# A change to a kernel

A Trainium2 kernel in raw Bass. Each change is traced through the code before it is run; then its result is given, and at the end why.

## The inputs

From the reference program:

~~~python
D_MODEL = 1024
BATCH = 1
SEQ = 512
DEPTH = 1
ATTN_HEADS = 8
HEAD_DIM = 64
ATTN_WIDTH = ATTN_HEADS * HEAD_DIM
CONV_GROUPS = 8
CONV_CH = D_MODEL - ATTN_WIDTH
MIX_WIDTH = ATTN_WIDTH + CONV_CH
IN_COLS = 3 * ATTN_WIDTH + 2 * CONV_CH
CONV_KERNEL = 31
MOBA_BLOCK = 256
MOBA_TOPK = 3
Q_CHUNK = 128
NUM_BUCKETS = 32
MAX_DISTANCE = 128
D_FF = -(-8 * D_MODEL // (3 * 256)) * 256
RMS_EPS = 1e-6
LN_EPS = 1e-5
NEG_INF = -1e30
ATTN_SCALE = HEAD_DIM ** -0.5
DEPTH_2 = 2
ROT_DIM = HEAD_DIM // 4
ROPE_THETA = 500000.0
Q_BLOCK = 128
EPS = 1e-6
FOX_HEADS = D_MODEL // (2 * HEAD_DIM)
FOX_WIDTH = FOX_HEADS * HEAD_DIM
FOX_FGATE_BIAS = 3.0
DIFF_V_DIM = 2 * HEAD_DIM
DIFF_HEADS = D_MODEL // (2 * DIFF_V_DIM)
DIFF_WIDTH = DIFF_HEADS * DIFF_V_DIM
DSA_HEADS = D_MODEL // (2 * HEAD_DIM)
DSA_NOPE = HEAD_DIM - ROT_DIM
DSA_WIDTH = DSA_HEADS * HEAD_DIM
DSA_KV_RANK = 128
IDX_HEADS = 4
IDX_DIM = 64
IDX_TOPK_MAX = 256
SB_HEADS = D_MODEL // (2 * HEAD_DIM)
D_FF_2 = 2816
def setup_inputs(seed=0):
    out = dict(first_inputs(seed))
    for name, value in second_inputs(seed + 1).items():
        if name != "x":
            out[name + "_2"] = value
    return out
def setup_inputs(seed=0):
    import zlib
    import numpy as np
    out = dict(_drawn_inputs(seed))
    spreads = {}
    factors = {'mix_norm_g': 3.44,
     'conv_ln_g': 2.782,
     'ffn_norm_g': 3.068,
     'ffn_norm_2': 2.965,
     'final_norm_2': 8.077,
     'ev_fgate_b_2': 26.624,
     'ev_subln_2': 4.281,
     'od_kv_norm_2': 8.0,
     'ffn_conv_b_2': 2.908}
    for name, (base, spread) in spreads.items():
        noise = np.random.default_rng([zlib.crc32(name.encode()), seed]).standard_normal(out[name].shape)
        drawn = base * np.exp(spread * noise) if base else spread * noise
        out[name] = __import__('jax').numpy.asarray(drawn.astype(out[name].dtype))
    for name, factor in factors.items():
        out[name] = (out[name] * factor).astype(out[name].dtype)
    return out
~~~

## The kernel

This version passes the check below. Parts that the changes do not touch are left out, as marked.

~~~python
from contextlib import ExitStack
import math
import numpy as np
import concourse.bass as bass
from concourse import mybir
F32 = mybir.dt.float32
F32R = mybir.dt.float32r
BF16 = mybir.dt.bfloat16
I32 = mybir.dt.int32
ALU = mybir.AluOpType
ACT = mybir.ActivationFunctionType
AX = mybir.AxisListType
P = 128
S = 512
D = 1024
DC = D // P
HD = 64
HEADS = 8
FF = 2816
FC = FF // P
QT = S // P
TAPS = 31
PADL = TAPS - 1
RANK = 128
IDXH = 4
# ... lines 26 to 57 left out
FILL, LOWS = {}, {}
_f = _l = 0
for _name, _h, _k in FILLS:
    FILL[_name], LOWS[_name] = _f, _l
# ... lines 62 to 67 left out
def bank_free():
    free = {}
    for name, k in PHASES:
        for j in range(4 if name.startswith("down") else k):
# ... lines 72 to 74 left out
            elif name == "in1":
                free[o] = ("glu", j + 1) if j < 4 else ("qkv", j - 3)
            elif name in ("in2", "in3"):
# ... lines 78 to 84 left out
def plan_units():
    units, n, m, k = {1: [], 2: [], 3: []}, 0, 0, 0
    for group, (t, kind, p) in enumerate((t, kind, p) for t, kind in KINDS for p in range(4)):
        m = 0 if p == 0 else m
        for qt in range(QT):
            u = Unit()
            u.t, u.kind, u.p, u.qt, u.w = t, kind, p, qt, P * (qt + 1)
            u.n, u.m, u.group, u.first, u.last = n, m, group, qt == 0, qt == QT - 1
            n, m, k = n + 1, m + 1, k + (kind != "sb")
# ... lines 94 to 96 left out
KINDS = ((1, "moba"), (2, "fox"), (2, "diff"), (3, "sb"), (3, "dsa"))
# ... lines 98 to 101 left out
SEMS = (
    "consts", "x_in", "x_in2", "pos_in", "bias_in", "rows_out", "bias_out", "fg_out", "nc_in",
    "whi", "wlo", "slab",
    "sq", "sums", "root", "rstd", "u",
    "ahi", "alo", "x",
    "acc", "afree", "evg", "ev",
    "lin", "fconv", "fstep", "silu", "h", "hhi", "hlo",
    "pad", "glu_g", "glu", "taps", "ln_sum", "ln_act", "ln_dve", "brow_mm", "brow_ev", "masks",
# ... lines 110 to 117 stand in the diff
def build(nc, weights, vectors, x_in, positions, bias_rows, buckets, uk, uv,
          squares, ramp, out):
    ctx = ExitStack()
    decay_dram = nc.dram_tensor("decay_rows_scratch", (HEADS, S), F32, kind="Internal").ap()
    rows_dram = nc.dram_tensor("bias_rows_scratch", (HEADS, 640), F32, kind="Internal").ap()
    with ctx:
        def sb(name, shape, dt=F32):
            return ctx.enter_context(nc.sbuf_tensor(name, shape, dt))
        sb("to_kilobyte", [P, 224])
        xT = sb("xT", [P, DC, S])
        a_hi = sb("a_hi", [P, DC, S], F32R)
        a_lo = sb("a_lo", [P, DC, S], F32R)
        raw = sb("raw", [P, 2, 2048])
        w_hi = sb("w_hi", [P, 2, 2048], F32R)
        w_lo = sb("w_lo", [P, 2, 2048], F32R)
        tmp = sb("tmp", [P, 6, S])
        cosT = sb("cosT", [P, S])
        sinT = sb("sinT", [P, S])
        vec = sb("vec", [P, NCOL])
        sq_f = sb("sq_f", [P, 3, P])
        causal = sb("causal", [P, 520], BF16)
        ident_b = sb("ident_b", [P, P], BF16)
        small = sb("small", [P, 16])
        stat = sb("stat", [P, 8, 4])
        sb("to_kilobyte2", [P, 208])
        ones, ident, rotm = sq_f[:, 0, :], sq_f[:, 1, :], sq_f[:, 2, :]
# ... lines 144 to 146 left out
        def area(*wanted):
            with ExitStack() as here:
                return [here.enter_context(nc.sbuf_tensor(n, s, d)) for n, s, d in wanted]
        h_hi, h_lo = area(("h_hi", [P, FC, S], F32R), ("h_lo", [P, FC, S], F32R))
        common = [("ring", [P, 8, S], F32), ("pT", [P, 4, S], F32)]
        ring1, pT1, qk1, v1, bias_t, cu, cacc, brow, bb, oh = area(
            *[(n + "1", s, d) for n, s, d in common],
            ("qk1", [P, 8, S], F32), ("v1", [P, QT, 512], F32), ("bias_t", [P, HEADS, S], F32),
            ("cu", [P, 4, PADL + S], F32), ("cacc", [P, 4, S], F32), ("brow", [HEADS, 640], F32),
            ("bb", [33, HEADS], F32), ("oh", [33, 640], F32))
        ring2, pT2, qk2, v2, ncb, cq_t = area(
# ... lines 158 to 168 stand in the diff
        PT = {1: pT1, 2: pT2, 3: pT3}
        QK = {1: qk1, 2: qk2, 3: qk3}
# ... lines 171 to 176 stand in the diff
            return RING[u.t][:, (2 * u.n + lane) % 8, 0:u.w]
        def lane_scores(u, lane):
            return ps[:, 2 * (u.n % 2) + lane, 0:u.w]
        def lanes_of(u):
            return (0,) if u.kind == "diff" else (0, 1)
        sem = {name: ctx.enter_context(nc.semaphore("s_" + name)) for name in SEMS}
# ... lines 183 to 204 left out
        def _(pool):
            def wait(name, value):
                pool.wait_ge(sem[name], value)
            pool.dma_start(ring1[:, 0:2, :].rearrange("p a b -> p (a b)")[:, 0:520], ramp
                           ).then_inc(sem["pos_in"], 16)
            pool.dma_start(tmp[:, 4, :].bitcast(I32), positions.to_broadcast([P, S])).then_inc(sem["pos_in"], 16)
# ... lines 211 to 215 left out
            for h in range(HEADS):
                mirrored = bass.AP(tensor=rows_dram.tensor, offset=h * 640, ap=[[1, P], [1, S]])
                pool.dma_start(bias_t[:, h, :], mirrored).then_inc(sem["bias_out"], 16)
            def add_squares(k):
                for c in range(1, DC):
# ... lines 221 to 223 left out
                    nc.gpsimd.tensor_tensor(tmp[:, 3, :], tmp[:, 0, :] if c == 1 else tmp[:, 3, :],
                                            tmp[:, c % 2, :], ALU.add).then_inc(sem["acc"], 1)
# ... lines 226 to 229 left out
            for h in range(HEADS):
                row = bass.AP(tensor=decay_dram.tensor, offset=h * S, ap=[[0, P], [1, S]])
# ... lines 232 to 234 left out
            for u in runs_of(2)[0]:
# ... lines 236 to 238 left out
                for lane in range(2):
                    h = 2 * u.p + lane
                    nc.gpsimd.tensor_scalar(tmp[:, a + lane, 0:u.w], ncb[:, h, 0:u.w],
                                            cq_t[:, u.qt, h:h + 1], None, ALU.add).then_inc(sem["age"], 1)
# ... lines 243 to 248 left out
            pool.dma_start(wuk[:, :, :], uk).then_inc(sem["l3_in"], 16)
            pool.dma_start(wuv[:, :], uv).then_inc(sem["l3_in"], 16)
            add_squares(6)
        @block.tensor
        def _(pe):
            def wait(name, value):
                pe.wait_ge(sem[name], value)
# ... lines 256 to 259 left out
            def feature_major(slot, bank, hi, lo, k0, nk, start, stop, fill=None, halves=(0, 1), at=0):
                for k in range(nk):
                    if fill is not None:
                        fill(k0 + k)
                    for half in halves:
                        c = (at + k) * 256 + half * P
                        wh, wl = w_hi[:, slot, c:c + P], w_lo[:, slot, c:c + P]
                        dst = ps[:, bank + half, :]
                        pe.matmul(dst, wh, hi[:, k0 + k, :], start=start and k == 0, stop=False)
                        pe.matmul(dst, wh, lo[:, k0 + k, :], start=False, stop=False)
                        last = pe.matmul(dst, wl, hi[:, k0 + k, :], start=False,
                                         stop=stop and k == nk - 1)
                return last
            def token_major(slot, bank):
                for t in range(QT):
                    dst = ps[:, bank + t // 2, (t % 2) * 256:(t % 2) * 256 + 256]
                    for k in range(DC):
# ... lines 277 to 280 left out
                        last = pe.matmul(dst, al, w_hi[:, slot, c:c + 256], start=False, stop=k == DC - 1)
# ... lines 282 to 284 left out
            def project(name, j, fill=None, halves=(0, 1), tokens=False):
                n, o = BASE[name] + j, PAIR[name] + j
                slab_waits(n, o)
                bank = 2 * (o % 2)
                if tokens:
                    last = token_major(n % 2, bank)
                else:
                    last = feature_major(n % 2, bank, a_hi, a_lo, 0, DC, True, True, fill, halves)
                last.then_inc(sem["slab"], 1)
# ... lines 294 to 296 left out
            def last_out(name):
                n, o = BASE[name] + 3, PAIR[name] + 3
                slab_waits(n, o)
                for k in range(DC):
                    last = feature_major(n % 2, 2 * (o % 2), a_hi, a_lo, k, 1, k == 0, k == DC - 1, at=k)
                    last.then_inc(sem["afree" if k < DC - 1 else "slab"], 1)
# ... lines 303 to 306 left out
            def out_half(name, j, k0, fill=lambda k: None):
# ... lines 308 to 310 left out
                for k in range(k0, k0 + 4):
                    fill(k)
                    for half in range(2):
                        c = k * 256 + half * P
                        wh, wl = w_hi[:, n % 2, c:c + P], w_lo[:, n % 2, c:c + P]
                        dst = ps[:, 2 * (o % 2) + half, :]
                        pe.matmul(dst, wh, a_hi[:, k, :], start=k == 0, stop=False)
                        pe.matmul(dst, wh, a_lo[:, k, :], start=False, stop=False)
                        last = pe.matmul(dst, wl, a_hi[:, k, :], start=False, stop=k == DC - 1)
                if k0:
                    last.then_inc(sem["slab"], 1)
            def out_proj(name, fill):
                wait("oev", UNITS[int(fill[-1])][-1].group + 1)
                wait("alo", LOWS[fill] + (4 if fill != "att3" else 0))
                for j in range(3):
                    project(name, j)
                last_out(name)
            def ffn_up(name, norm, k):
                project(name, 0, in_fill(norm))
                late_sum(k)
                project(name, 1)
                free, value = BANK_FREE[PAIR[name]]
                with pe.Fori(0, FC // 2 - 1) as i:
                    for j in range(2):
# ... lines 335 to 338 left out
                        feature_major(n % 2, 2 * (o % 2), a_hi, a_lo, 0, DC, True, True
# ... lines 340 to 360 left out
                    wait("rope_t", r - 1)
                pe.matmul(ps[:, BT + r % 2, :], rotm, QK[t][:, chunk, :], start=True,
                          stop=True).then_inc(sem["rot"], 1)
            def scores(u):
# ... lines 365 to 382 stand in the diff
                    for lane in range(2):
                        pe.matmul(lane_scores(u, lane)[:, u.w - P:u.w], ident_b[:, :], causal[:, 385:513],
                                  start=False, stop=True).then_inc(sem["sc"], 1)
            def turn(u):
                for lane in lanes_of(u):
                    diff = u.kind == "diff"
                    wait("pr", 2 * u.n + (2 if diff else lane + 1))
                    if u.n >= 1:
                        wait("pt", 2 * (u.n - 1) + (2 if diff else lane + 1))
                    e = lane_ring(u, lane)
                    for b in range(u.qt + 1):
                        m = pe.transpose(ps[:, BT + lane, b * P:(b + 1) * P], e[:, b * P:(b + 1) * P], ident)
                    m.then_inc(sem["tr"], 2 if diff else 1)
# ... lines 396 to 431 stand in the diff
                    if i + AHEAD < n:
# ... lines 433 to 440 stand in the diff
                        h = run[i - 3].p
                        wait("df_sq", h + 1)
                        if h:
                            wait("df_ln", h)
# ... lines 445 to 449 left out
            for j in range(10):
                project("in1", j, in_fill("norm0") if j == 0 else None, tokens=j >= 8)
# ... lines 452 to 462 left out
            wait("oev", UNITS[1][-1].group + 1)
# ... lines 464 to 471 left out
            project("out1", 2)
# ... lines 473 to 478 left out
            pe.matmul(ps[:, 6, 0:2], sq_f[0:HD, 0, :], small[0:HD, 0:2], start=True,
                      stop=True).then_inc(sem["lam_mm"], 1)
            project("in2", 0, in_fill("norm3"), halves=(0,))
            for j in range(1, 6):
                project("in2", j)
            wait("fg_dve", 4)
            for t in range(QT):
# ... lines 486 to 488 left out
            for j in range(6, 10):
                project("in2", j, tokens=j >= 9)
# ... lines 491 to 493 left out
            for j in range(10, 13):
                project("in2", j, tokens=True)
# ... lines 496 to 498 left out
            for run in runs_of(2):
                attend(run)
# ... lines 501 to 503 left out
            def latent():
                wait("kv_sq", 1)
                pe.matmul(ps[:, 6, :], ones, tmp[:, 2, :], start=True, stop=True).then_inc(sem["kv_sum"], 1)
            def index_logits():
                for b in range(1, QT):
                    for h in range(IDXH):
                        g = (b - 1) * IDXH + h
                        if g >= 2:
                            wait("lg_relu", g - 1)
                        f = slice(HD * (h % 2), HD * (h % 2) + HD)
                        pe.matmul(ps[:, 6 + g % 2, 0:P * (b + 1)], qk3[f, 2 + h // 2, b * P:(b + 1) * P],
                                  qk3[f, 1, 0:P * (b + 1)], start=True, stop=True).then_inc(sem["lg_mm"], 1)
            project("in3", 0, in_fill("norm5"))
            project("in3", 1)
            wait("qkv", QKV["in3"] + 1)
            for t in range(QT):
                m = pe.transpose(ps[:, 7, t * P:(t + 1) * P], qk3[:, 0, t * P:(t + 1) * P], ident)
            m.then_inc(sem["iw_tr"], 1)
            rotate(3, 8, 0)
            rotate(3, 9, 1)
            project("in3", 2, halves=(0,))
# ... lines 525 to 527 left out
            project("in3", 3)
            latent()
            wait("rope", 12)
            wait("kv_root", 1)
            wait("iw_ev", 1)
            index_logits()
            project("in3", 4)
# ... lines 535 to 560 stand in the diff
            ffn_down("down3", 2, 7)
        @block.scalar
        def _(act):
            A = nc.scalar
            def wait(name, value):
                act.wait_ge(sem[name], value)
            def split(n):
# ... lines 568 to 572 left out
                A.copy(w_hi[:, n % 2, :], raw[:, n % 2, :]).then_inc(sem["whi"], 1)
            def squares_of(k, c):
# ... lines 575 to 580 left out
                elif c >= 2:
# ... lines 582 to 589 left out
            def parts(name, a):
                for c in range(DC):
                    wait("u", DC * a + c + 1)
                    A.copy(a_hi[:, c, :], tmp[:, 2 + c % 2, :]).then_inc(sem["ahi"], 1)
# ... lines 594 to 602 left out
            def high(name, k, c):
# ... lines 604 to 608 left out
                A.activation(a_hi[:, c, :], xT[:, c, :], ACT.Copy, scale=col("gain", DC * k + c)
                             ).then_inc(sem["ahi"], 1)
# ... lines 611 to 622 left out
            def ffn_first():
                with act.Fori(0, FC // 2) as i:
                    act.preload_act_table_set("silu_and_others")
                    for j in range(2):
# ... lines 627 to 629 left out
                        A.copy(w_hi[:, n % 2, :], raw[:, n % 2, :]).then_inc(sem["whi"], 1)
# ... lines 631 to 633 left out
                        A.copy(h_hi[:, i * 2 + j, :], tmp[:, 3 + j, :]).then_inc(sem["hhi"], 1)
            def ffn_conv(name, f):
                cols = COL["ffn2" if f == 1 else "ffn3"]
                with act.Fori(0, FC // 2) as i:
                    act.preload_act_table_set("silu_and_others")
                    for j in range(2):
# ... lines 640 to 642 left out
                        A.copy(w_hi[:, n % 2, :], raw[:, n % 2, :]).then_inc(sem["whi"], 1)
# ... lines 644 to 657 left out
                        A.copy(h_hi[:, i * 2 + j, :], tmp[:, 3 + j, :]).then_inc(sem["hhi"], 1)
# ... lines 659 to 665 left out
            def sticks(u):
                for lane in range(2):
# ... lines 668 to 670 left out
                    A.activation(tmp[:, (2 * u.m + lane) % 6, 0:u.w], lane_scores(u, lane), ACT.Sigmoid, scale=-1.0
# ... lines 672 to 674 left out
                for lane in range(2):
                    A.activation(lane_ring(u, lane), lane_scores(u, lane), ACT.Sigmoid).then_inc(sem["taken"], 1)
            def move(u):
                if u.n >= 2:
                    wait("pv", u.n - 1)
                for lane in lanes_of(u):
                    diff = u.kind == "diff"
                    wait("tr", 2 * u.n + (2 if diff else lane + 1))
                    A.copy(PT[u.t][:, (2 * u.n + lane) % 4, 0:u.w], ps[:, BT + lane, 0:u.w]
                           ).then_inc(sem["pt"], 2 if diff else 1)
            def out_chunk(u):
                return (4 if u.kind in ("diff", "sb") else 0) + u.p
            def attend(run):
                n, kind = len(run), run[0].kind
                ends = {i: u for i, u in enumerate(run) if u.last}
                for i in range(-AHEAD, n + 6):
                    a = i + AHEAD
                    if a < n:
                        if kind == "sb":
                            sticks(run[a])
                        else:
# ... lines 696 to 702 stand in the diff
                    if kind == "diff":
                        if i - 2 in ends:
                            u = ends[i - 2]
                            wait("pv", u.n + 1)
                            if u.p:
                                wait("df_sum", u.p)
                            A.activation(tmp[:, 0, :], ps[:, BO + u.group % 2, :], ACT.Square
                                         ).then_inc(sem["df_sq"], 1)
                        if i - 4 in ends:
                            u = ends[i - 4]
# ... lines 713 to 716 left out
                            if u.p:
                                wait("oev", u.group)
                            A.activation(tmp[:, 2, :], tmp[:, 1, :], ACT.Exp, scale=-0.5
                                         ).then_inc(sem["df_root"], 1)
                        if i - 6 in ends:
# ... lines 722 to 738 stand in the diff
            act.wait_ge(sem["consts"], 32)
            wait("rope_dve", 1)
            root(0)
            split(0)
# ... lines 743 to 750 left out
            for j in range(10):
# ... lines 752 to 760 left out
                if j >= 4:
# ... lines 762 to 766 left out
                    else:
                        A.copy(v1[:, :, 256 * (j - 8):256 * (j - 7)], bank.rearrange(
# ... lines 769 to 779 left out
            for c in range(4):
# ... lines 781 to 784 left out
                A.copy(a_hi[:, 4 + c, :], tmp[:, c, :]).then_inc(sem["ahi"], 1)
# ... lines 786 to 806 left out
            for run in runs_of(2):
                attend(run)
# ... lines 809 to 813 left out
            for j in range(11):
                split(BASE["in3"] + j + 2)
                if j == 2:
                    wait("qkv", QKV["in3"] + 3)
                    A.activation(tmp[:, 2, :], ckv[:, :], ACT.Square).then_inc(sem["kv_sq"], 1)
                if j == 3:
                    wait("kv_sum", 1)
                    A.activation(tmp[:, 4, :], ps[:, 6, :], ACT.Sqrt, bias=col("eps"), scale=1.0 / RANK
                                 ).then_inc(sem["kv_root"], 1)
                    for g in range(12):
                        b = 1 + g // IDXH
                        wait("lg_mm", g + 1)
                        if g >= 2:
# ... lines 827 to 840 stand in the diff
            out_phase("down3", 7)
            root(7)
        @block.vector
        def _(dve):
            Vv = nc.vector
            def wait(name, value):
                dve.wait_ge(sem[name], value)
            def split(n):
# ... lines 849 to 851 left out
                Vv.tensor_tensor(w_lo[:, n % 2, :], raw[:, n % 2, :], w_hi[:, n % 2, :].bitcast(F32),
                                 ALU.subtract).then_inc(sem["wlo"], 1)
            def low(c, src, n):
                wait("ahi", n)
                Vv.tensor_tensor(a_lo[:, c, :], src, a_hi[:, c, :].bitcast(F32), ALU.subtract
                                 ).then_inc(sem["alo"], 1)
            def normed(k, name, a):
                wait("rstd", k + 1)
                for c in range(DC + 1):
# ... lines 861 to 866 left out
                    if c:
                        low(c - 1, tmp[:, 2 + (c - 1) % 2, :], FILL[name] + c)
# ... lines 869 to 874 left out
            def out_phase(name):
                per = 3 if name.startswith("down") else 1
                for p in range(4):
                    for t in range(per):
                        n = BASE[name] + per * p + t
                        if t == per - 1:
                            wait("slab", n + 1)
                            bank = 2 * ((PAIR[name] + p) % 2)
                            for half in range(2):
                                c = 2 * p + half
                                Vv.tensor_tensor(xT[:, c, :], xT[:, c, :], ps[:, bank + half, :], ALU.add
                                                 ).then_inc(sem["x"], 1)
                        split(n + 2)
            def low_x(name, k, c):
                wait("ahi", FILL[name] + c + 1)
                Vv.scalar_tensor_tensor(out=a_lo[:, c, :], in0=xT[:, c, :], scalar=col("gain", DC * k + c),
                                        in1=a_hi[:, c, :].bitcast(F32), op0=ALU.mult, op1=ALU.subtract
                                        ).then_inc(sem["alo"], 1)
            def add_x(name, p):
                wait("slab", BASE[name] + p + 1)
                for half in range(2):
                    c = 2 * p + half
                    Vv.tensor_tensor(xT[:, c, :], xT[:, c, :], ps[:, 2 * ((PAIR[name] + p) % 2) + half, :],
                                     ALU.add).then_inc(sem["x"], 1)
# ... lines 899 to 914 left out
            def ffn_first():
                with dve.Fori(0, FC // 2) as i:
                    for j in range(2):
# ... lines 918 to 921 left out
                        Vv.tensor_tensor(w_lo[:, n % 2, :], raw[:, n % 2, :], w_hi[:, n % 2, :].bitcast(F32),
                                         ALU.subtract).then_inc(sem["wlo"], 1)
# ... lines 924 to 931 left out
            def h_low(i, f, j):
                dve.wait_ge(sem["hhi"], i * 2 + (FC * f + j + 1))
                Vv.tensor_tensor(h_lo[:, i * 2 + j, :], tmp[:, 3 + j, :], h_hi[:, i * 2 + j, :].bitcast(F32),
                                 ALU.subtract).then_inc(sem["hlo"], 1)
            def ffn_conv(name, f):
                cols = COL["ffn2" if f == 1 else "ffn3"]
                with dve.Fori(0, FC // 2) as i:
                    for j in range(2):
# ... lines 940 to 946 left out
                        Vv.tensor_tensor(w_lo[:, n % 2, :], raw[:, n % 2, :], w_hi[:, n % 2, :].bitcast(F32),
                                         ALU.subtract).then_inc(sem["wlo"], 1)
                        for tap in (1, 0):
                            for g in (1, 0):
# ... lines 951 to 957 left out
                                step = Vv.scalar_tensor_tensor(out=to, in0=tmp[:, g, 0:S - lag], scalar=w, in1=to,
                                                               op0=ALU.mult, op1=ALU.add)
# ... lines 960 to 973 left out
            def taps(count):
                for _ in range(count):
# ... lines 976 to 979 left out
                    src = cu[:, c, j:j + S]
                    if j == 0:
                        wait("glu", c + 1)
                        Vv.tensor_scalar(cacc[:, c, :], src, col("conv_w", c * TAPS), col("conv_b", c),
                                         ALU.mult, ALU.add).then_inc(sem["taps"], 1)
                    else:
                        wait("taps", latest[c])
                        Vv.scalar_tensor_tensor(out=cacc[:, c, :], in0=src, scalar=col("conv_w", c * TAPS + j),
                                                in1=cacc[:, c, :], op0=ALU.mult, op1=ALU.add
# ... lines 989 to 991 left out
            def move_features(name, j, dst, scale, halves=2):
# ... lines 993 to 995 left out
                Vv.tensor_scalar(dst, ps[:, bank:bank + halves, :], scale, None, ALU.mult
# ... lines 997 to 1003 left out
            def rope(t, r, chunk):
# ... lines 1005 to 1011 left out
                Vv.tensor_tensor(x, x, sc, ALU.add).then_inc(sem["rope"], 1)
            def taken(u):
                if u.n >= 4:
                    wait("tr", 2 * (u.n - 4) + 2)
                for lane in range(2):
                    h = 2 * u.p + lane
                    slot = (2 * u.n + lane) % 8
                    dst, src = lane_ring(u, lane), lane_scores(u, lane)
                    wait("sc", 2 * u.n + lane + 1)
                    if u.kind == "moba":
                        mask = bias_t[:, h, 0:u.w][:, ::-1]
                    elif u.kind == "fox":
                        wait("dec", u.m + 1)
                        mask = tmp[:, (2 * u.m + lane) % 4, 0:u.w]
                    elif u.kind == "diff":
                        mask = causal[:, S - u.w:S]
                    else:
                        mask = selm[:, u.qt, 0:u.w]
                    Vv.tensor_tensor_reduce(out=dst, in0=src, in1=mask, scale=-1.0, scalar=3e38, op0=ALU.add,
                                            op1=ALU.min, accum_out=stat[:, slot, 0:1]).then_inc(sem["taken"], 1)
            def sb_left(u):
                t = [tmp[:, (2 * u.m + lane) % 6, 0:u.w] for lane in range(2)]
                for lane in range(2):
                    wait("sb_act", 2 * u.m + lane + 1)
                    back = t[lane][:, ::-1]
# ... lines 1037 to 1042 left out
            def factors(u):
# ... lines 1044 to 1047 left out
                if u.kind != "diff":
# ... lines 1049 to 1056 left out
                Vv.scalar_tensor_tensor(out=e, in0=e, scalar=stat[:, a, 2:3], in1=e2, op0=ALU.mult,
                                        op1=ALU.add).then_inc(sem["pr"], 2)
            fills = {"att1": 0, "att2": 0, "att3": 0}
            def attend(run, spare=lambda: None):
                n, kind = len(run), run[0].kind
                ends = {i: u for i, u in enumerate(run) if u.last}
                name = f"att{run[0].t}"
                for i in range(-AHEAD, n + 6):
                    a = i + AHEAD
                    if a < n and kind != "sb":
                        taken(run[a])
                    if 0 <= a - 1 < n:
                        if kind == "sb":
                            sb_left(run[a - 1])
                        else:
# ... lines 1072 to 1078 stand in the diff
                        wait("ahi", FILL[name] + fills[name])
                        Vv.tensor_tensor(a_lo[:, c, :], ps[:, BO + u.group % 2, :],
                                         a_hi[:, c, :].bitcast(F32), ALU.subtract).then_inc(sem["oev"], 1)
                    if kind == "diff" and i - 5 in ends:
                        u = ends[i - 5]
                        wait("df_root", u.p + 1)
                        if u.p:
                            wait("alo", LOWS[name] + u.p)
                        Vv.scalar_tensor_tensor(out=tmp[:, 3, :], in0=ps[:, BO + u.group % 2, :],
                                                scalar=small[:, 6:7], in1=tmp[:, 2, :], op0=ALU.mult,
                                                op1=ALU.mult).then_inc(sem["oev"], 1)
                    if kind == "diff" and i - 6 in ends:
# ... lines 1091 to 1108 stand in the diff
                           ).then_inc(sem["masks"], 1)
            Vv.tensor_copy(ident_b[:, :], ident)
            wait("masks", 1)
            Vv.memset(cu[:, :, 0:PADL], 0.0).then_inc(sem["pad"], 1)
            n_rope = 0
# ... lines 1114 to 1124 left out
            rope_step(Vv.tensor_scalar(turns, ang, 1.0 / (2 * math.pi), MAGIC, ALU.mult, ALU.add))
            wait("rope_dve", 3)
            Vv.tensor_scalar(turns, turns, MAGIC, None, ALU.subtract).then_inc(sem["pad"], 1)
            wait("pad", 2)
            for part, value in enumerate(TWO_PI):
                rope_step(Vv.scalar_tensor_tensor(out=ang, in0=turns, scalar=-value, in1=ang,
                                                  op0=ALU.mult, op1=ALU.add))
# ... lines 1132 to 1135 left out
            for j in range(10):
                o = PAIR["in1"] + j
                if j < 4:
                    wait("glu_g", j + 1)
                    Vv.tensor_tensor(cu[:, j, PADL:PADL + S], ps[:, 2 * (o % 2), :], tmp[:, 0, :], ALU.mult
# ... lines 1141 to 1155 left out
            for c in range(4):
                Vv.scalar_tensor_tensor(out=cacc[:, c, :], in0=ps[:, BT, :], scalar=-1.0 / 512,
                                        in1=cacc[:, c, :], op0=ALU.mult, op1=ALU.add).then_inc(sem["ln_dve"], 1)
# ... lines 1159 to 1162 left out
            for c in range(4):
                low(4 + c, tmp[:, c, :], FILL["att1"] + 5 + c)
# ... lines 1165 to 1169 left out
            lam = vec[0:HD, COL["lam"]:COL["lam"] + 4]
            Vv.tensor_tensor(small[0:HD, 0:2], lam[:, 0:2], lam[:, 2:4], ALU.mult).then_inc(sem["lam_dve"], 1)
            wait("lam_act", 1)
            Vv.tensor_tensor(small[:, 4:5], small[:, 3:4], small[:, 2:3], ALU.subtract).then_inc(sem["lam_dve"], 1)
            wait("lam_dve", 2)
            Vv.tensor_scalar(small[:, 5:6], small[:, 4:5], -LAM_INIT, None, ALU.add)
            Vv.tensor_scalar(small[:, 6:7], col("subln"), 1.0 - LAM_INIT, None, ALU.mult).then_inc(sem["lam_dve"], 1)
            wait("lam_dve", 3)
            for j in range(13):
# ... lines 1179 to 1192 left out
                if j == 1:
                    wait("fg_act", 3)
                    Vv.tensor_tensor(fg[:, 2, :], fg[:, 2, :], fg[:, 1, :], ALU.subtract).then_inc(sem["fg_dve"], 1)
# ... lines 1196 to 1215 left out
            def top_rounds(count):
                for _ in range(count):
# ... lines 1218 to 1220 left out
                    for b in range(3):
                        if r:
                            wait("topr", 3 * (r - 1) + b + 1)
                        Vv.max(max8[:, b, :], score[:, b, 0:P * (b + 2)]).then_inc(sem["top8"], 1)
                    for b in range(3):
                        wait("top8", 3 * r + b + 1)
                        Vv.match_replace(score[:, b, 0:P * (b + 2)], max8[:, b, :], score[:, b, 0:P * (b + 2)],
                                         TAKEN).then_inc(sem["topr"], 1)
                    done_top[0] += 1
            def index_scores():
                wait("iw_tr", 1)
                Vv.tensor_scalar(iwq[:, :, :], ps[:, 7, :].rearrange("p (t f) -> p t f", f=P)[:, :, 32:36],
                                 IDXH ** -0.5, None, ALU.mult).then_inc(sem["iw_ev"], 1)
                for b in range(3):
                    Vv.memset(score[:, b, 0:P * (b + 1)], 0.0)
                    Vv.tensor_copy(score[:, b, P * (b + 1):P * (b + 2)], tri_b).then_inc(sem["score"], 1)
            def add_heads():
                wait("iw_ev", 1)
                for g in range(12):
                    b, h = g // IDXH, g % IDXH
                    wait("lg_relu", g + 1)
                    wait("score", 3 + g)
                    dst = score[:, b, 0:P * (b + 2)]
                    Vv.scalar_tensor_tensor(out=dst, in0=tmp[:, g % 2, 0:P * (b + 2)],
                                            scalar=iwq[:, b + 1, h:h + 1], in1=dst, op0=ALU.mult,
                                            op1=ALU.add).then_inc(sem["score"], 1)
            for j in range(11):
                if j == 0:
                    move_features("in3", 0, qk3[:, 0:2, :], 1.0)
                elif j == 1:
                    move_features("in3", 1, qk3[:, 2:4, :], 1.0)
                elif j == 2:
                    move_features("in3", 2, ckv[:, :].unsqueeze(1), 1.0, halves=1)
                elif j < 9:
                    move_features("in3", j, qk3[:, 2 * (j - 3) + 4:2 * (j - 3) + 6, :],
                                  1.0 if j >= 7 else SCALE)
                else:
                    move_tokens("in3", j, v3, 256 * (j - 9))
                split(BASE["in3"] + j + 2)
                if j == 1:
# ... lines 1261 to 1263 left out
                    Vv.tensor_scalar(qk3[:, 0, :], qk3[:, 0, :], col("rope_rows"), None, ALU.mult
                                     ).then_inc(sem["kv_dve"], 1)
# ... lines 1266 to 1269 left out
                if j == 3:
                    wait("kv_root", 1)
                    Vv.reciprocal(tmp[:, 5, :], tmp[:, 4, :]).then_inc(sem["pad"], 1)
                    wait("pad", 3)
                    Vv.scalar_tensor_tensor(out=ckv[:, :], in0=ckv[:, :], scalar=col("kv_norm"),
                                            in1=tmp[:, 5, :], op0=ALU.mult, op1=ALU.mult
                                            ).then_inc(sem["kv_dve"], 1)
                    add_heads()
                if j == 4:
                    rope(3, 12, 4)
                    rope(3, 13, 5)
                if j == 5:
                    rope(3, 14, 6)
# ... lines 1283 to 1288 stand in the diff
            Vv.tensor_copy(selm[:, 0, 0:P], tri_b).then_inc(sem["selm"], 1)
# ... lines 1290 to 1298 stand in the diff
            out_phase("down3")
            normed_residual(7)
def bucket_rows():
    dist = np.arange(640) - 127
# ... lines 1303 to 1315 left out
def slabs(w, columns):
# ... lines 1317 to 1319 left out
    for cols in columns:
        cols = np.concatenate([cols, np.full(256 - len(cols), -1)]).astype(np.int64)
        out.append(w[:, cols].reshape(K // P, P, 256).transpose(1, 0, 2))
    return out
def pack_weights(w_in, w_out, w_gate, w_up, w_down, ev_in, ev_out, od_in, od_out, ffn_in, ffn_out):
# ... lines 1325 to 1349 left out
    ckv, ckr, ciq, ciw, cik, sq = 512, 640, 656, 912, 916, 980
    res += slabs(od_in, [
        np.concatenate([r(ckr, 16), none(16), r(ciw, 4), none(28), r(ckr, 16), none(48), r(cik, 64), r(cik, 64)]),
        r(ciq, 256), r(ckv, 128), r(0, 256), r(256, 256)] + [r(sq + 256 * j, 256) for j in range(6)])
# ... lines 1354 to 1356 left out
    return np.stack(res).reshape(len(res), P, 2048)
def pack_vectors(gains, conv_w, conv_b, ln_g, ln_b, ffn_w, ffn_b, subln, kv_norm, fgate_b, lams):
# ... lines 1359 to 1361 left out
    put("gain", np.concatenate([g.reshape(DC, P).T for g in gains], axis=1))
    put("conv_w", conv_w.T.reshape(4, P, TAPS).transpose(1, 0, 2).reshape(P, 4 * TAPS))
    for name, a in (("conv_b", conv_b), ("ln_g", ln_g), ("ln_b", ln_b)):
        put(name, a.reshape(4, P).T)
    for layer, name in enumerate(("ffn2", "ffn3")):
        both = np.concatenate([ffn_w[layer], ffn_b[layer][None]], axis=0)
        put(name, both.reshape(4, 2, FC, P).transpose(3, 2, 1, 0).reshape(P, FC * 8))
    put("subln", subln.reshape(P, 1))
    put("kv_norm", kv_norm.reshape(P, 1))
    put("fgate_b", fgate_b.reshape(HEADS, 1))
    put("lam", np.stack(lams, axis=1))
    row = np.arange(P) % HD
# ... lines 1374 to 1379 left out
def kernel(**inputs):
# ... lines 1381 to 1385 left out
    uk = a["od_w_uk_2"][0].transpose(1, 2, 0)
    uk = np.concatenate([np.zeros((HEADS, 16, RANK), np.float32), uk], axis=1)
    arrays = {
# ... lines 1389 to 1395 left out
            a["ffn_conv_w_2"], a["ffn_conv_b_2"], a["ev_subln_2"][0], a["od_kv_norm_2"][0],
            a["ev_fgate_b_2"][0],
            [a["ev_lambda_q1_2"][0], a["ev_lambda_q2_2"][0], a["ev_lambda_k1_2"][0], a["ev_lambda_k2_2"][0]]),
        "x_in": a["x"][0].T.reshape(DC, P, S),
# ... lines 1400 to 1406 stand in the diff
    }
    arrays = {k + "_dram": np.ascontiguousarray(v) for k, v in arrays.items()}
    args = [nc.dram_tensor(k, v.shape, mybir.dt.from_np(v.dtype), kind="ExternalInput").ap()
            for k, v in arrays.items()]
    out = nc.dram_tensor("out_dram", (DC, P, S), F32, kind="ExternalOutput").ap()
    build(nc, *args, out)
    r = run_bass_kernel_spmd(nc, [arrays], core_ids=[0])
    return r.results[0]["out_dram"].reshape(D, S).T.reshape(1, S, D)
~~~

## The check

Each version is built for the chip and then run in the instruction-level simulator with its race detector on. The run must end, and the outputs must be finite and agree with the reference within bounds. A version can fail by a data race, a semaphore race, a deadlock, NaN or inf, wrong values, a read of memory that it has not written, or a refusal by the build. The simulator fills memory that was never written with NaN and refuses most reads of bytes that still belong to an earlier tile.

## Change 1, to the kernel above

~~~diff
--- before.py
+++ after.py
@@ -110,8 +110,8 @@
     "rope_dve", "rope_act",
     "qkv", "rot", "rope_t", "rope_c", "rope", "fg_act", "fg_dve", "cq_mm", "cq_ev", "age", "dec",
     "lam_dve", "lam_mm", "lam_act",
-    "l3_in", "kv_sq", "kv_sum", "kv_root", "kv_dve", "kv_tr", "kv_ev", "iw_tr", "iw_ev",
-    "lg_mm", "lg_relu", "score", "top8", "topr", "selm", "qa_mm", "qa_ev", "qa_ev2", "ol_ev", "ol_ev2", "uv_mm",
+    "l3_in", "kv_sq", "kv_sum", "kv_root", "kv_dve", "v_mm", "v_ev", "k_mm", "k_ev", "iw_tr", "iw_ev",
+    "lg_mm", "lg_relu", "score", "top8", "topr", "selm",
     "sc", "taken", "ex", "rc", "pr", "tr", "pt", "pv", "sb_act", "sb_dve",
     "df_e2", "df_sq", "df_sum", "df_ln", "df_root", "oev",
 )
@@ -158,11 +158,10 @@
             *[(n + "2", s, d) for n, s, d in common],
             ("qk2", [P, 16, S], F32), ("v2", [P, QT, 1024], F32), ("ncb", [P, HEADS, S], F32),
             ("cq_t", [P, QT, HEADS], F32))
-        ring3, pT3, qk3, v3, ckv, ckv_t, olat, wuk, wuv, iwq, score, selm, max8 = area(
+        ring3, pT3, qk3, v3, ckv, v4, wuk, wuv, iwq, score, selm, max8 = area(
             *[(n + "3", s, d) for n, s, d in common],
             ("qk3", [P, 16, S], F32), ("v3", [P, QT, 512], F32), ("ckv", [P, S], F32),
-            ("ckv_t", [P, QT, RANK], F32), ("olat", [P, 2, S], F32),
-            ("wuk", [P, 4, RANK], F32), ("wuv", [P, 512], F32), ("iwq", [P, QT, IDXH], F32),
+            ("v4", [P, QT, 512], F32), ("wuk", [RANK, 4, P], F32), ("wuv", [P, 512], F32), ("iwq", [P, QT, IDXH], F32),
             ("score", [P, 3, S], F32), ("selm", [P, 4, S], BF16), ("max8", [P, 3, 8], F32))
         fg = tmp[0:HEADS, 3:6, :]
         RING = {1: ring1, 2: ring2, 3: ring3}
@@ -171,6 +170,7 @@
         V = {1: v1, 2: v2, 3: v3}
         ps = ctx.enter_context(nc.psum_tensor("ps", [P, 8, 512], F32))
         BX, BT, BO = 3, 4, 6
+        KEYS = (1, 2, 3, 0)
         def lane_rows(lane):
             return slice(HD * lane, HD * lane + HD)
         def lane_ring(u, lane):
@@ -365,18 +365,14 @@
                 q = slice(u.qt * P, (u.qt + 1) * P)
                 if u.n >= 2:
                     wait("taken", 2 * (u.n - 1))
-                if u.kind == "dsa":
-                    for lane in range(2):
-                        pe.matmul(lane_scores(u, lane), qk3[:, 8 + 2 * u.p + lane, q], ckv[:, 0:u.w],
-                                  start=True, stop=False)
                 for lane in range(2):
                     f = lane_rows(lane)
                     if u.kind == "dsa":
-                        qq, kk = qk3[f, 4 + u.p, q], qk3[f, 0, 0:u.w]
+                        qq, kk = qk3[f, 4 + u.p, q], qk3[f, KEYS[u.p], 0:u.w]
                     else:
                         c = 8 if u.kind in ("diff", "sb") else 0
                         qq, kk = QK[u.t][f, c + u.p, q], QK[u.t][f, c + 4 + u.p, 0:u.w]
-                    m = pe.matmul(lane_scores(u, lane), qq, kk, start=u.kind != "dsa", stop=u.kind != "sb")
+                    m = pe.matmul(lane_scores(u, lane), qq, kk, start=True, stop=u.kind != "sb")
                     if u.kind != "sb":
                         m.then_inc(sem["sc"], 1)
                 if u.kind == "sb":
@@ -396,36 +392,35 @@
             def values(u):
                 wait("pt", 2 * u.n + 2)
                 if u.first and u.group >= 2:
-                    wait("oev", u.group if u.kind == "dsa" else u.group - 1)
+                    wait("oev", u.group - 1)
                 q = slice(u.qt * P, (u.qt + 1) * P)
                 for b in range(u.qt + 1):
                     for lane in lanes_of(u):
                         h = 2 * u.p + lane
                         p = PT[u.t][:, (2 * u.n + lane) % 4, b * P:(b + 1) * P]
-                        if u.kind == "dsa":
-                            vv, dst = ckv_t[:, b, :], ps[:, BO + lane, q]
-                        elif u.kind == "diff":
+                        if u.kind == "diff":
                             vv, dst = v2[:, b, 512 + u.p * P:512 + (u.p + 1) * P], ps[:, BO + u.group % 2, q]
                         else:
-                            vv = V[u.t][:, b, h * HD:(h + 1) * HD]
+                            vv = (v4 if u.kind == "dsa" else V[u.t])[:, b, h * HD:(h + 1) * HD]
                             dst = ps[lane_rows(lane), BO + u.group % 2, q]
                         m = pe.matmul(dst, vv, p, start=b == 0, stop=b == u.qt)
                 m.then_inc(sem["pv"], 1)
-            def absorb(p):
-                for lane in range(2):
-                    if p >= 2:
-                        wait("qa_ev2" if lane else "qa_ev", p - 1)
-                    f = lane_rows(lane)
-                    pe.matmul(ps[:, 2 * (p % 2) + lane, :], wuk[f, p, :], qk3[f, 4 + p, :], start=True,
-                              stop=True).then_inc(sem["qa_mm"], 1)
-            def from_latent(u):
-                wait("ol_ev", u.p + 1)
-                wait("ol_ev2", u.p + 1)
-                for lane in range(2):
-                    h = 2 * u.p + lane
-                    m = pe.matmul(ps[lane_rows(lane), BO, :], wuv[:, h * HD:(h + 1) * HD], olat[:, lane, :],
-                                  start=True, stop=True)
-                m.then_inc(sem["uv_mm"], 1)
+            def expand_values(t):
+                if t == 0:
+                    pe.wait_ge(sem["l3_in"], 32)
+                    wait("kv_dve", 2)
+                    wait("lg_relu", 12)
+                if t >= 2:
+                    wait("v_ev", t - 1)
+                pe.matmul(ps[:, 6 + t % 2, :], ckv[:, t * P:(t + 1) * P], wuv[:, :], start=True, stop=True
+                          ).then_inc(sem["v_mm"], 1)
+            def expand_keys(p):
+                if p < 2:
+                    wait("v_ev", p + 3)
+                else:
+                    wait("k_ev", p - 1)
+                pe.matmul(ps[:, 6 + p % 2, :], wuk[:, p, :], ckv[:, :], start=True, stop=True
+                          ).then_inc(sem["k_mm"], 1)
             def attend(run):
                 n, kind = len(run), run[0].kind
                 for i in range(-AHEAD, n + 4):
@@ -433,8 +428,6 @@
                         scores(run[i + AHEAD])
                     if 0 <= i < n:
                         turn(run[i])
-                    if kind == "dsa" and 0 <= i - 2 < n and run[i - 2].last:
-                        from_latent(run[i - 2])
                     if 1 <= i <= n:
                         values(run[i - 1])
                     if kind == "diff" and 0 <= i - 3 < n and run[i - 3].last:
@@ -535,26 +528,27 @@
             wait("qkv", QKV["in3"] + 4)
             rotate(3, 12, 4)
             rotate(3, 13, 5)
-            wait("kv_dve", 2)
-            wait("lg_relu", 12)
-            for t in range(QT):
-                m = pe.transpose(ps[:, 6, t * P:(t + 1) * P], ckv[:, t * P:(t + 1) * P], ident)
-            m.then_inc(sem["kv_tr"], 1)
             project("in3", 5)
             wait("qkv", QKV["in3"] + 5)
             rotate(3, 14, 6)
             rotate(3, 15, 7)
-            for j in range(6, 11):
-                project("in3", j, tokens=j >= 9)
+            expand_values(0)
+            expand_values(1)
+            project("in3", 6)
+            expand_values(2)
+            expand_values(3)
+            project("in3", 7)
+            expand_keys(0)
+            expand_keys(1)
+            project("in3", 8)
+            expand_keys(2)
+            expand_keys(3)
+            project("in3", 9, tokens=True)
+            project("in3", 10, tokens=True)
             wait("qkv", QKV["in3"] + 11)
             wait("rope", 16)
-            wait("kv_ev", 1)
+            wait("k_ev", 4)
             attend(runs_of(3)[0])
-            pe.wait_ge(sem["l3_in"], 32)
-            for p in range(4):
-                absorb(p)
-            wait("qa_ev", 4)
-            wait("qa_ev2", 4)
             attend(runs_of(3)[1])
             out_proj("out3", "att3")
             ffn_up("up3", "norm6", 6)
@@ -696,7 +690,7 @@
                             exps(run[a])
                     if 0 <= i < n:
                         move(run[i])
-                    if kind in ("moba", "fox", "sb") and i - 2 in ends:
+                    if kind != "diff" and i - 2 in ends:
                         u = ends[i - 2]
                         wait("pv", u.n + 1)
                         A.copy(a_hi[:, out_chunk(u), :], ps[:, BO + u.group % 2, :]).then_inc(sem["ahi"], 1)
@@ -722,17 +716,6 @@
                             u = ends[i - 6]
                             wait("oev", u.group + 1)
                             A.copy(a_hi[:, out_chunk(u), :], tmp[:, 3, :]).then_inc(sem["ahi"], 1)
-                    if kind == "dsa":
-                        if i - 1 in ends:
-                            u = ends[i - 1]
-                            wait("pv", u.n + 1)
-                            if u.p:
-                                wait("uv_mm", u.p)
-                            A.copy(olat[:, 0, :], ps[:, BO, :]).then_inc(sem["ol_ev"], 1)
-                        if i - 2 in ends:
-                            u = ends[i - 2]
-                            wait("uv_mm", u.p + 1)
-                            A.copy(a_hi[:, out_chunk(u), :], ps[:, BO, :]).then_inc(sem["ahi"], 1)
             act.preload_act_table_set("natural_log_exp_and_others")
             for c in range(DC):
                 squares_of(0, c)
@@ -827,14 +810,12 @@
                             wait("score", 3 + g - 1)
                         A.activation(tmp[:, g % 2, 0:P * (b + 1)], ps[:, 6 + g % 2, 0:P * (b + 1)], ACT.Relu
                                      ).then_inc(sem["lg_relu"], 1)
-                if j == 4:
-                    wait("kv_tr", 1)
-                    A.copy(ckv_t[:, :, :], ps[:, 6, :].rearrange("p (t r) -> p t r", t=QT)).then_inc(sem["kv_ev"], 1)
+                if j in (5, 6):
+                    for t in (2 * j - 10, 2 * j - 9):
+                        wait("v_mm", t + 1)
+                        A.copy(v4[:, t, :], ps[:, 6 + t % 2, :]).then_inc(sem["v_ev"], 1)
             attend(runs_of(3)[0])
             act.preload_act_table_set("natural_log_exp_and_others")
-            for p in range(4):
-                wait("qa_mm", 2 * p + 1)
-                A.copy(qk3[:, 8 + 2 * p, :], ps[:, 2 * (p % 2), :]).then_inc(sem["qa_ev"], 1)
             attend(runs_of(3)[1])
             late_phase("out3", 6)
             ffn_conv("up3", 2)
@@ -1072,7 +1053,7 @@
                             factors(run[a - 1])
                     if 0 <= i < n:
                         spare()
-                    if kind in ("moba", "fox", "sb") and i - 2 in ends:
+                    if kind != "diff" and i - 2 in ends:
                         u = ends[i - 2]
                         fills[name] += 1
                         c = (4 if kind == "sb" else 0) + u.p
@@ -1091,18 +1072,6 @@
                         u = ends[i - 6]
                         fills[name] += 1
                         low(4 + u.p, tmp[:, 3, :], FILL[name] + fills[name])
-                    if kind == "dsa" and i - 1 in ends:
-                        u = ends[i - 1]
-                        wait("pv", u.n + 1)
-                        if u.p:
-                            wait("uv_mm", u.p)
-                        Vv.tensor_copy(olat[:, 1, :], ps[:, BO + 1, :]).then_inc(sem["ol_ev2"], 1)
-                    if kind == "dsa" and i - 2 in ends:
-                        u = ends[i - 2]
-                        fills[name] += 1
-                        wait("ahi", FILL[name] + fills[name])
-                        Vv.tensor_tensor(a_lo[:, u.p, :], ps[:, BO, :], a_hi[:, u.p, :].bitcast(F32),
-                                         ALU.subtract).then_inc(sem["oev"], 1)
             dve.wait_ge(sem["consts"], 32)
             dve.wait_ge(sem["pos_in"], 32)
             Vv.tensor_copy(causal[:, :], ring1[:, 0:2, :].rearrange("p a b -> p (a b)")[:, 0:520]
@@ -1283,6 +1252,11 @@
                     rope(3, 15, 7)
                 if j >= 4:
                     top_rounds(2)
+                if j in (7, 8):
+                    for p in (2 * j - 14, 2 * j - 13):
+                        wait("k_mm", p + 1)
+                        Vv.tensor_tensor(qk3[:, KEYS[p], :], ps[:, 6 + p % 2, :], qk3[:, 0, :], ALU.add
+                                         ).then_inc(sem["k_ev"], 1)
             attend(runs_of(3)[0], lambda: top_rounds(1))
             top_rounds(TOPK // 8)
             wait("topr", 3 * TOPK // 8)
@@ -1290,9 +1264,6 @@
             for b in range(3):
                 Vv.tensor_scalar(selm[:, b + 1, 0:P * (b + 2)], score[:, b, 0:P * (b + 2)], TAKEN / 2, NEG,
                                  ALU.is_gt, ALU.mult).then_inc(sem["selm"], 1)
-            for p in range(4):
-                wait("qa_mm", 2 * p + 2)
-                Vv.tensor_copy(qk3[:, 9 + 2 * p, :], ps[:, 2 * (p % 2) + 1, :]).then_inc(sem["qa_ev2"], 1)
             attend(runs_of(3)[1])
             late_phase("out3", "norm6", 6)
             ffn_conv("up3", 2)
@@ -1400,7 +1371,7 @@
         "positions": a["positions_2"],
         "bias_rows": bias_rows,
         "buckets": bucket_rows(),
-        "uk": uk.reshape(4, P, RANK).transpose(1, 0, 2),
+        "uk": uk.reshape(4, P, RANK).transpose(2, 0, 1),
         "uv": a["od_w_uv_2"][0].reshape(RANK, 512),
         "squares": square_tables(),
         "ramp": np.where(np.arange(520)[None, :] - 384 > np.arange(P)[:, None], NEG, 0).astype(np.float32),
~~~

### Trace

1. Hunks, in order.
- SEMS: eight names leave (`kv_tr`, `kv_ev`, `qa_mm`, `qa_ev`, `qa_ev2`, `ol_ev`, `ol_ev2`, `uv_mm`); `v_mm`, `v_ev`, `k_mm`, `k_ev` enter.
- Layer 3 area: `ckv_t` and `olat` leave, `v4` [P,4,512] enters, `wuk` becomes [RANK,4,P].
- `KEYS = (1, 2, 3, 0)`.
- `scores`: dsa loses the latent matmul and reads `qk3[f, KEYS[u.p], ...]`, with `start=True`.
- `values`: dsa reads `v4`, banks 6/7 by group parity, wait `oev` at `u.group - 1`.
- `absorb`, `from_latent` leave; `expand_values`, `expand_keys` enter, banks 6 and 7.
- PE in3 tail: expansions lie between projections 5 to 9; `k_ev` 4 is waited before attention.
- ACT: dsa takes the common output copy; v4 copies at j = 5, 6.
- DVE: dsa takes the common low part; key additions at j = 7, 8.
- Host: `uk` transposed (2,0,1).

2. Space. Layer 3 per partition: ring3 16384, pT3 8192, qk3 32768, v3 8192, ckv 2048, v4 8192, wuk 2048, wuv 2048, iwq 64, score 6144, selm 4096, max8 96: 90272 bytes. Before, ckv_t and olat held 2048 + 4096 where v4 holds 8192, so 88224. Layer 2 is 24576 + 32768 + 16384 + 16384 + 128 = 90240, so the peak of the overlaid areas grows by only 32 bytes. The printed permanent buffers before them add to 119440 plus 4*NCOL. Printed vector columns suggest NCOL near 570, so about 121.7 KB; with 90272 that is about 212.0 KB against about 212,800 (about 208 KiB usable, the Trainium skill on SBUF size). NCOL and lines 144 to 146 are left out, so the sum is not exact, but it leaves several hundred bytes, and growth is 32.

3. Moved addresses. wuk is at area offset 75776 and wuv at 77824, previously 73728 and 75776. They overlie h_lo chunks 15 and 16 (h_lo starts at 45056) and ncb. Can the Pool DMA land under the down2 reads? Its gate is in lines 243 to 248, left out. Both old and new places lie within h_lo and ncb, so a gate on the end of down2 covers both; nothing printed shows a narrower gate. v4 at 67584 to 75776 overlies h_lo 11 to 14; ACT writes it only after `v_mm`, which PE raises after in3 work and therefore after down2's matmuls.

4. Operands of the values. `pe.matmul(ps[:, 6 + t % 2, :], ckv[:, t*P:(t+1)*P], wuv[:, :])`: stationary is 128 rank rows by 128 tokens, moving is 128 by 512, output 512 fp32 columns, one bank. The result is tokens by head features, so `v4[:, b, h*HD:(h+1)*HD]` is head h. ckv is ready through `kv_dve` 2, wuv and wuk through `l3_in` 32, the full count of two DMAs.

5. Operands of the keys. Host `uk.reshape(4, P, RANK).transpose(2, 0, 1)` gives [RANK,4,P], matching wuk and its DMA. `wuk[:, p, :]` by `ckv` gives 128 features of pair p by 512 tokens. The 16 zero rows per head remain at the rope positions, and chunk 0 was multiplied by `rope_rows` and rotated. Their sum is therefore nope keys plus rope keys. The old score was (uk q)·ckv + q·chunk0, the same sum by associativity.

6. Does filling chunks 1, 2, 3 destroy index operands still needed? `index_logits` reads chunks 1 to 3. `expand_values(0)` waits `lg_relu` 12, which follows all twelve logit matmuls, and the first `k_mm` is later on PE. DVE waits `k_mm` before writing. Chunk 0 is needed by p = 0, 1, 2, and p = 3 overwrites it last, in place. The rope result in chunk 0 is ordered to the DVE read: PE waits `rope` 12 before the logits and only later raises `k_mm`. Between p = 2's read and p = 3's write of chunk 0 both are on DVE, a strict FIFO. The warning in the skill's DRAIN paragraph concerns reads after writes, and this is a write after a read. The overwrite likely closes.

7. Banks 6 and 7 by hand. t=0: `lg_relu` 12 frees both banks. t=1 uses bank 7, same wait. t=2 waits `v_ev` 1, t=3 `v_ev` 2. Keys p=0 waits `v_ev` 3 (t=2, bank 6), p=1 waits `v_ev` 4 (t=3, bank 7), p=2 waits `k_ev` 1, p=3 `k_ev` 2. Attention waits `k_ev` 4. Every wait names the last reader of the same bank. The `v_ev` 4 wait also orders v4 for later PE reads. DVE key additions have one PSUM input and one SBUF input, both from partition 0, output in SBUF: legal.

8. Deadlock? ACT j=5 issues its split of slab 7 first, then waits `v_mm` 1 and 2. PE after project 5 does rotations 14 and 15; the latter waits `rope_t` 14, raised by DVE at j=5 after its own split of slab 7, whose whi ACT has already made. So PE reaches the expansions. Project 6 needs slab 6, split at j=4. ACT j=6 splits slab 8, then waits `v_mm` 3, 4; PE gives them after project 6 and `v_ev` 1, 2. DVE j=7 moves projection 7, splits slab 9, then waits `k_mm` 1, 2, which PE issues after project 7 with `v_ev` 3, 4 from ACT j=6. Project 8's low slab was made at DVE j=6. DVE j=8 waits `k_mm` 3, 4 after project 8; PE needs `k_ev` 1, 2 from j=7. Project 9's slab is made at j=7, project 10's at j=8 before the wait. No cycle.

9. Common output path for dsa. Groups run 12 to 15 for sb and 16 to 19 for dsa. Group 16 uses bank 6, last used by group 14; wait `oev` 15 means groups 0 to 14 read out. Group 19 waits 18, which covers group 17. ACT waits `pv` for the last unit, copies `a_hi[:, u.p, :]`, raises `ahi`; DVE waits `FILL + fills`, subtracts, raises `oev` once. Four sb and four dsa fills give the old totals, and `out_proj` waits `oev` 20 as before. ACT and DVE do not read that bank together, since DVE waits `ahi`. PE meanwhile writes the other bank.

10. Score and value flags. Two lanes use separate score banks, each with `start=True, stop=True`. In values, lane 0 writes partitions 0 to 63 and lane 1 64 to 127, so their zero regions differ by quadrant. Different q columns finish one after another, and clearing bits leaves data intact.

11. Removed waits. The qa and ol waits ordered only absorbed queries and `olat`, both gone. Run 0 uses qk3 chunks 8 to 15 as sb data, and nothing overwrites them now. Bank reuse at the start of dsa scores is kept by `wait("taken", 2 * (u.n - 1))`. No printed line still names a removed semaphore.

12. No fault follows from the printed lines. The riskiest access is the overwrite of qk3 chunks 1 to 3 and 0 by the keys, likely closed by `wait("lg_relu", 12)` ahead of `k_mm` and by `KEYS` placing chunk 0 last. What remains is the unseen gate of the Pool DMA and the unseen part of the space sum. The forecast is a pass.

Verdict before the run: it passes the check (chance of passing: 87 in 100).

### Result

The version failed with a data race.

~~~text
RaceCondition: Single-core race (core 0)
READ(selm) without proper synchronization with prior op WRITE(selm) which is DVE instruction #1257, but this READ is only synchronized with DVE instructions through #1254.
Prior Instruction I-10684 : DVE TensorCopy wait:S[s_topr]>=48 out=[dt.bfloat16@selm_set:[[2048, 128], [1, 128]]] in=[dt.bfloat16@causal_set+384:[[520, 128], [1, 128]]]  update:S[s_selm]++1
Current Instruction I-10690 : DVE TENSOR_TENSOR_REDUCE_ADD_MIN wait:S[s_sc]>=129 out=[dt.float32@ring3_set:[[4096, 128], [1, 128]], dt.float32@stat_set:[[32, 128], [1, 1]]] in=[dt.float32@ps_set:[[4096, 128], [1, 128]], dt.bfloat16@selm_set:[[2048, 128], [1, 128]], 300000000000000000000000000000000000000, -1] isa_opcode=174 verify=True op_name=TENSOR_TENSOR_REDUCE_ADD_MIN rd1_en=True subdim=0 shape=CustomDveShape.TTSS imm2=0.0 row=1 perf_max=0 stateful=False 
~~~

## Trying a fix

DVE I-10684 is `Vv.tensor_copy(selm[:, 0, 0:P], tri_b)`, instruction #1257. I-10690, the first dsa `taken`, reads that mask after `s_sc`>=129 and is ordered only through #1254. Unit n is 64, so 129 is its lane 0 score; that matmul waits for earlier `taken` counts, not for `selm`. Before the change PE waited `qa_ev2` 4, raised by DVE copies after the four mask writes, before these scores. The removed `qa_ev2` copies and waits therefore also ordered `selm`, which step 11 overlooked. DVE queue order does not cover a read after a write. A repair must supply a completion wait: one copy plus three `tensor_scalar` raise `selm` four times. Waiting on DVE before attention covers every mask row and leaves PE free.

~~~diff
--- before.py
+++ after.py
@@ -1265,4 +1265,5 @@
                 Vv.tensor_scalar(selm[:, b + 1, 0:P * (b + 2)], score[:, b, 0:P * (b + 2)], TAKEN / 2, NEG,
                                  ALU.is_gt, ALU.mult).then_inc(sem["selm"], 1)
+            wait("selm", 4)
             attend(runs_of(3)[1])
             late_phase("out3", "norm6", 6)
~~~

All four mask writes precede `wait("selm", 4)` on DVE, so each later `taken` read is ordered after them. Their own inputs are already ordered, and nothing on another engine is needed to raise the count, so no deadlock follows. No space changes. The count assumes that no left-out line raises `selm`. The remaining risk is another order lost with the absorbed path, or a value fault in the dsa run that the race hid; the printed waits show neither. Chance of passing: 90 in 100.

The patched version passed the check.

The pass confirms that the missing order on `selm` was the only fault the check found; the patched version was not run on a chip. `wait("selm", 4)` cures it and keeps the whole change. It asks slightly more than the first dsa unit needs, whose row is ready at 1; the later rows are ready at 2 to 4. The count of four assumes that no left-out line raises `selm`, a guess the pass does not settle. The printed code shows no second place to mend.

## Why change 1 failed

The rule is that queue order alone does not synchronise a DVE read after a DVE write. Before the change, the order left the DVE with the query copies, passed through PE and came back with the score semaphore.

The Trainium skill's VectorE page says the same, but measured that one intervening DVE op removes the stale read. Here three `tensor_scalar` stand between the copy and the first dsa read, so harm on a chip is unlikely.

The trace in hindsight. Step 11 is wrong: "The qa and ol waits ordered only absorbed queries and `olat`". It took each wait to protect only the buffer it was named for. The diff shows the removed `qa_ev2` copies directly after the `selm` writes in the DVE stream. Searching the printed lines of the failing version for `selm` shows increments and no wait.

No step visited the mask read at all: steps 9 and 10 treat outputs, scores and values, but not `mask = selm[:, u.qt, 0:u.w]`. Step 12's "No fault follows from the printed lines" is therefore false too: the writes, the read and the removed wait are all printed, and neither the key overwrite nor the unseen lines that it names as the remaining risk was the fault.

Step 6 knew the warning about DVE reads after writes and weighed it only at qk3 chunk 0, where it rightly found a write after a read. Step 8 places `rope_t` 14 at DVE j=5. Rotations are numbered from 0, so with one raise per rotation, which the left-out lines would have to show, that count comes from rotation 13 at j=4. PE then waits for an earlier event, and the finding of no cycle stands.

The byte sums of steps 2 and 3 recount correctly. The NCOL figure stays an estimate.

To carry over. When a change removes a round trip between engines, list every earlier write on the incrementing engine, not just the buffer the semaphore is named for, and find what now orders each later read. On the DVE that includes its own read after write: a semaphore that is raised but never waited on marks the place to look.
